# A change to a kernel

A Trainium2 kernel in raw Bass. Each change is traced through the code before it is run; then its result is given, and at the end why.

## The inputs

From the reference program:

~~~python
D_MODEL = 1024
BATCH = 1
SEQ = 2048
DEPTH = 2
MIX_WIDTH = D_MODEL
BRANCH = MIX_WIDTH // 2
GLA_HEADS = 4
GLA_DK = BRANCH // 2 // GLA_HEADS
GLA_DV = BRANCH // GLA_HEADS
GLA_RANK = 16
GLA_TAU = 16.0
GLA_CHUNK = 64
SGU_GROUPS = 4
SGU_CHUNK = 128
SGU_CH = BRANCH // SGU_GROUPS
RET_HEADS = 4
RET_DK = BRANCH // 2 // RET_HEADS
RET_DV = BRANCH // RET_HEADS
RET_CHUNK = 128
ROPE_BASE = 10000.0
POOL_WINDOWS = (2, 4, 8, 16)
POOL_CH = BRANCH // len(POOL_WINDOWS)
DN_ALPHA = (2 * DEPTH) ** 0.25
DN_BETA = (8 * DEPTH) ** -0.25
LN_EPS = 1e-5
EVEN_SIZES = (GLA_HEADS * GLA_DK, GLA_HEADS * GLA_DK, BRANCH, BRANCH, GLA_RANK,
              BRANCH, BRANCH, BRANCH)
ODD_SIZES = (RET_HEADS * RET_DK, RET_HEADS * RET_DK, BRANCH, BRANCH,
             BRANCH, BRANCH)
DEPTH_2 = 1
H_A = 4
DK_A = 128
DV_A = 128
W_A = H_A * DV_A
CONV_W = 4
CHUNK = 64
H_B = 4
R_KV = 128
DV_B = 128
W_B = H_B * DV_B
H_IDX = 8
D_IDX = 64
TOPK_MAX = 256
Q_BLOCK = 128
N_BUCKETS = 32
def setup_inputs(seed=0):
    out = dict(first_inputs(seed))
    for name, value in second_inputs(seed + 1).items():
        if name != "x":
            out[name + "_2"] = value
    return out
def setup_inputs(seed=0):
    import zlib
    import numpy as np
    out = dict(_drawn_inputs(seed))
    spreads = {}
    factors = {'l0_w_a2': 3.321,
     'l0_b_a': 7.945,
     'l0_gla_norm_g': 3.48,
     'l0_sgu_ln_g': 8.0,
     'l0_sgu_ln_b': 8.0,
     'l0_b_s': 5.332,
     'l1_ret_norm_g': 3.554,
     'l1_pool_scale': 7.653,
     'b_ada_2': 4.463,
     'g_gdn_2': 14.971,
     'g_kv_2': 8.0,
     'rel_bias_2': 5.045,
     'g_post_2': 3.889}
    for name, (base, spread) in spreads.items():
        noise = np.random.default_rng([zlib.crc32(name.encode()), seed]).standard_normal(out[name].shape)
        drawn = base * np.exp(spread * noise) if base else spread * noise
        out[name] = __import__('jax').numpy.asarray(drawn.astype(out[name].dtype))
    for name, factor in factors.items():
        out[name] = (out[name] * factor).astype(out[name].dtype)
    return out
~~~

## The kernel

This version passes the check below. Parts that the changes do not touch are left out, as marked.

~~~python
import math
from contextlib import ExitStack
import numpy as np
import concourse.bass as bass
from concourse import mybir
F32 = mybir.dt.float32
BF16 = mybir.dt.bfloat16
I32 = mybir.dt.int32
ALU = mybir.AluOpType
ACT = mybir.ActivationFunctionType
AX = mybir.AxisListType
P = 128
# ... lines 13 to 313 left out
        S = sb("S", [P, 2, P])
# ... lines 315 to 792 left out
        S = sb("S", [P, 2, P])
# ... lines 794 to 1346 left out
        S = sb("S", [P, 4, P])
# ... lines 1348 to 1944 left out
                    nxt.normalise(dve, 0)
                dve.wait_ge(*osq_ready.upto(i))
                dve.tensor_reduce(so[:], osq[:], AX.X, ALU.add).then_inc(*so_ready.inc())
                if not b.last:
                    sums_qk(j)
                dve.wait_ge(*ro_ready.upto(i))
                dve.wait_ge(*gz_ready.upto(i))
                dve.wait_ge(oa_stored.sem, 16 * i + 1)
                for h in range(4):
                    dve.scalar_tensor_tensor(oa[:, h * P:(h + 1) * P], by_head[7][:, h, :], ro[:, h:h + 1], gz[:, h, :],
                                             ALU.mult, ALU.mult).then_inc(*(oa_ready if h == 3 else o).inc())
                if not b.last:
                    for stage in (normalise_qk, copy_kT, mask_products):
                        stage(j)
                else:
                    for n in range(2):
                        dve.wait_ge(*nxt.bias_made.upto(0, n + 1))
                        dve.tensor_copy(nxt.bias[:, 2 * n:2 * n + 2, :].rearrange("p h c -> p (h c)"), bank[(6, 4)[n]][:])\
                           .then_inc(*nxt.bias_ready.inc())
                o.end_block()
            over_pipeline(dve, body)
        @block.gpsimd
        def _(pool):
            o = Order(pool, orders["pool"])
            pool.wait_ge(*shift_ready.upto(0))
            def shift_h(i):
                pool.wait_ge(*hs_ready.upto(i))
                pool.tensor_tensor(hb[:], hb[:], shift_row[:], ALU.add).then_inc(*h_ready.inc())
            def spread_g(i):
                pool.wait_ge(loaded.sem, NSMALL)
                pool.wait_ge(*g_ready.upto(i))
                pool.tensor_tensor(gU[:], over_heads(seg[:, 0, :], 4), spread(g[:], P), ALU.mult).then_inc(*gU_ready.inc())
            def decay_keys(i, p):
                pool.wait_ge(*qkn_ready.upto(i))
                pool.tensor_tensor(kbg[:], kn[:], spread(bg[:], P), ALU.mult).then_inc(*o.inc())
                pool.tensor_tensor(kg[:], kn[:], spread(egc[:, p, 0:4], P), ALU.mult).then_inc(*kg_ready.inc())
            def decay_q(i):
                pool.wait_ge(*qT_ready.upto(i))
                pool.tensor_tensor(qgT[:], qT[:], eG[:], ALU.mult).then_inc(*qg_ready.inc())
            shift_h(0)
            shift_h(1)
            spread_g(0)
            shift_h(2)
            decay_keys(0, 0)
            decay_q(0)
            o.end_block()
            def body(b):
                i, j, p = b.i, b.i + 1, b.p
                pool.wait_ge(*L_ready.upto(i))
                for s in range(5):
                    if s >= 2:
                        pool.wait_ge(*X_made.upto(i, s - 1))
                    pool.tensor_tensor((Lm, Lm2)[s % 2][:], L[:], over_heads(lev[:, s + 1, :], 4), ALU.mult)\
                        .then_inc(*Lm_ready.inc())
                    if s == 1 and not b.last:
                        spread_g(j)
                pool.wait_ge(*zsig_ready.upto(i))
                pool.tensor_tensor(sgz[:], sgz[:], z[:, p, :], ALU.mult).then_inc(*o.inc())
                o.settle()
                pool.tensor_tensor(gz[:], sgz[:].rearrange("p (h t) -> p h t", h=4), over_heads(gdn_row[:], 4), ALU.mult)\
                    .then_inc(*gz_ready.inc())
                if not b.last3:
                    shift_h(b.i + 3)
                if not b.last:
                    decay_keys(j, b.q)
                    decay_q(j)
                if b.last2:
                    nxt.keep_rows(pool, i - BLOCKS + 2)
                o.end_block()
            over_pipeline(pool, body)
IDX_HEADS, IDX_DIM = 8, 64
O_QB, O_CKV, O_IW, O_Z, O_IQ, O_IK = 0, 512, 640, 648, 1160, 1672
S_QB, S_CKV, S_Z, S_IQ, S_IK, S_IW = (DELTA_W + n for n in (0, 512, 640, 1152, 1664, 1728))
SPARSE_W = 1800
SPARSE_PARTS = [[(O_IQ, S_IQ, 512)], [(O_CKV, S_CKV, 128), (O_IK, S_IK, 64), (O_IK + 64, S_IK, 64), (O_IW, S_IW, 8)],
                [(O_QB, S_QB, 512)], [(O_Z, S_Z, 512)]]
TOPK = 256
N_BUCKETS = 32
WIDE = 512
ROUNDS = 14
# ... lines 2025 to 2031 stand in the diff
def mixed_by(scores):
    return 2 * (7 * scores // 16)
class Varied(Signal):
    def __init__(self, sem, counts):
        self.sem, self.counts, self.first = sem, counts, 0
    def upto(self, i, k=None):
        return self.sem, sum(self.counts[:i]) + (self.counts[i] if k is None else k)
class SparseIn:
    def __init__(self, sem, arena, ahead, h_first, rows, g_kv, rel_bias, consts, bias, late, bias_scratch):
        flip_d, late_d, onehot_d = consts
        self.ahead, self.W_in, self.h_first = ahead, ahead.W_in, h_first
        self.hT, self.second, self.bias, self.late, self.scratch = h_first.hT, rows[:, 0, :], bias, late, bias_scratch
        beside = Carve(arena, KT * SPARSE_W)
        self.ikT, self.ckvT, self.ckvr = beside(SEQ), beside(SEQ), beside(BLOCKS, P)
        self.qbT = beside(8, P).rearrange("p (n h) t -> p n h t", n=2)
        self.z, self.catT, self.sgz = beside(2, 512), beside(D), beside(512)
        self.ckv, self.csq, self.cn, self.kv_row = (beside(P) for _ in range(4))
        self.iw, self.css, self.crs = beside(IDX_HEADS), beside(1), beside(1)
        self.sources = (late_d, row(g_kv), onehot_d, flip_d, rel_bias, row(rel_bias[N_BUCKETS - 1], N_BUCKETS))
        made = [3 if i < FIRST_TOPK else 4 for i in range(BLOCKS)]
        self.proj_made, self.proj_ready = Varied(sem("s_proj_made"), made), Varied(sem("s_proj_ready"), made)
        self.crs_ready, self.cn_ready, self.ckvr_ready, self.cT_made, self.cT_ready = (
            Signal(sem("s_" + n)) for n in ("crs", "cn", "ckvr", "cT_made", "cT"))
        self.h1_in, self.tables_in, self.skew_in, self.vec_stored = (
            Signal(sem("s_" + n)) for n in ("h1_in", "tables_in", "skew_in", "vec_stored"))
        self.rb_ready, self.vec_made, self.vec_ready = (Signal(sem("s_" + n)) for n in ("rb", "vec_made", "vec"))
        self.bias_made, self.bias_ready = Signal(sem("s_bias_made"), 2), Signal(sem("s_bias"), 2)
    def borrow(self, a, b):
        self.skew, self.flip = a[:, 0:D], b[:, 0:P]
        self.onehot, self.vec = b[0:N_BUCKETS, P:P + 384], b[0:4, 512:896]
        self.rb, self.rb31 = b[0:N_BUCKETS, 896:900], b[0:N_BUCKETS, 900:904]
    def load_tables(self, eng):
        places = (self.late[:], self.kv_row, self.onehot, self.flip, self.rb, self.rb31)
        for dst, src in zip(places, self.sources):
            eng.dma_start(dst, src).then_inc(self.tables_in.sem, 16)
    def tables(self):
        return self.tables_in.sem, 16 * len(self.sources)
    def load_skew(self, eng):
        eng.wait_ge(*self.vec_ready.upto(0))
        eng.dma_start(self.scratch, self.vec).then_inc(self.vec_stored.sem, 16)
        eng.wait_ge(self.vec_stored.sem, 16)
        for h in range(4):
            src = self.scratch[h]
            src = bass.AP(src.tensor, src.offset, [[1, P], [1, 2 * P]])
            eng.dma_start(self.skew[:, h * 2 * P:(h + 1) * 2 * P], src).then_inc(self.skew_in.sem, 16)
    def made(self, i, c):
        return c + 1 if i >= FIRST_TOPK else c
    def product(self, pe, banks, i, c, tiles):
        out_, source = banks[c % 2], self.second if i == 1 else self.hT
        if 0 in tiles:
            if self.made(i, c) == 1:
                if i == 1:
                    pe.wait_ge(self.h1_in.sem, 16)
                else:
                    pe.wait_ge(self.h_first.h_in.sem, 16 * max(i, 1))
            if i == 0 or (i, c) == (FIRST_TOPK, 0):
                pe.wait_ge(*self.ahead.weights(c))
            if (i, c) == (1, 1):
                pe.wait_ge(*self.proj_ready.upto(0))
            else:
                sem, n = self.proj_ready.upto(i, self.made(i, c))
                if n > 2:
                    pe.wait_ge(sem, n - 2)
        for t in tiles:
            if c == 3:
                for k in (2 * t, 2 * t + 1):
                    m = pe.matmul(out_[:], source[:, k * P:(k + 1) * P], self.W_in[:, k, O_Z:O_Z + 512],
                                  start=(k == 0), stop=(k == KT - 1))
            elif c == 1 and t == 1:
                for k in range(KT):
                    m = pe.matmul(out_[:, P:2 * P + IDX_HEADS], source[:, k * P:(k + 1) * P],
                                  self.W_in[:, k, O_CKV:O_CKV + P + IDX_HEADS], start=(k == 0), stop=(k == KT - 1))
            else:
                a = (O_IQ, O_IK, O_QB)[c] + t * P
                for k in range(KT):
                    m = pe.matmul(out_[:, t * P:(t + 1) * P], self.W_in[:, k, a:a + P], source[:, k * P:(k + 1) * P],
                                  start=(k == 0), stop=(k == KT - 1))
        if tiles[-1] == (1 if c == 1 else 3):
            m.then_inc(*self.proj_made.inc())
    def turn_latent(self, pe, to, i, ident):
# ... lines 2112 to 2155 left out
def sparse_layer(nc, x, w_uv, w_out, consts, gate_row, oa_in, out, own, rows, ident):
    iota_d, halves_d = consts
    with ExitStack() as ctx:
# ... lines 2159 to 2254 left out
        def _(pe):
# ... lines 2256 to 2270 left out
            for i in range(BLOCKS):
                n_pieces = pieces[i]
# ... lines 2273 to 2277 left out
                def logits(h, c):
# ... lines 2279 to 2281 left out
                    n = h * n_pieces + c
# ... lines 2283 to 2288 left out
                def transpose(h, c):
                    n = h * n_pieces + c
# ... lines 2291 to 2296 left out
                def values(h, c):
                    n = h * n_pieces + c
# ... lines 2299 to 2304 left out
                for c in range(n_pieces):
                    logits(0, c)
                for h in range(4):
# ... lines 2308 to 2318 left out
                    lead = min(3, n_pieces) if i >= BLOCKS - 1 else 0
# ... lines 2320 to 2326 left out
                    for c in range(n_pieces):
                        if c + lead < n_pieces:
                            logits(h + 1, c + lead)
                        if c + 1 < n_pieces:
# ... lines 2331 to 2362 left out
                            o = 64 * (h % 2)
                            pe.matmul(bank[IDX_BANKS[m % 4]][:, 0:w], iqT[o:o + 64, h // 2, :], ikT[o:o + 64, a:a + w],
                                      start=True, stop=True).then_inc(*idx_made.inc())
                if i == HELD:
                    pe.wait_ge(*catT_ready.upto(i))
                else:
                    mix(i, 0, EARLY_MIX)
                if FIRST_TOPK <= i + 1 < BLOCKS:
                    pe.wait_ge(*cT_ready.upto(min(i + 2, BLOCKS - 1)))
                    pe.wait_ge(*bad_ready.upto(i + 1))
                    pe.matmul(bank[4][0:1, 0:2], ones[:], bad[:], start=True, stop=True).then_inc(*nbad_made.inc())
                scores = scored[i + 2] if i + 2 < BLOCKS else 0
                mixed = 2 * KT if i == HELD else EARLY_MIX
                if scores:
                    pe.wait_ge(*proj_ready.upto(i + 2, 2))
                    for n in range(0, scores, 4):
                        score(n, n + 4)
                        then = mix_goal(n + 4, scores)
                        mix(i, mixed, then)
                        mixed = max(mixed, then)
                mix(i, mixed, 2 * KT)
        @block.scalar
        def _(act):
            o = Order(act, orders["act"])
            act.preload_act_table_set(TABLES)
            def project(i, c):
                if i < BLOCKS:
                    own.keep(act, o, bank, i, c, eps, iqT)
            def copy_ckvT(i):
                if i < BLOCKS:
                    own.copy_latent(act, bank[4], i)
            def search(j, turn, k):
                n = sum(a + b for a, b in SHARES[:turn]) + SHARES[turn][0] + k
                if k == 0:
                    act.wait_ge(*turn_act.upto(j, turn + 1))
                o.settle()
                act.activation(passed[:, 0:(j + 1) * P], acc[:, 0:(j + 1) * P], ACT.Sign, bias=nmid[:, 0:1],
                               accum_out=excess[:]).then_inc(*o.inc())
                o.settle()
                act.activation(above[:], excess[:], ACT.Sign, bias=few[:, 0:1]).then_inc(*o.inc())
                o.settle()
                act.activation(nmid[:], above[:], ACT.Identity, scale=nsteps[:, n + 1:n + 2], bias=nmid[:, 0:1])\
                   .then_inc(*(turn_dve if k + 1 == SHARES[turn][1] else o).inc())
            def root_rows(i, at):
                act.wait_ge(*y_made.upto(i))
                for half in range(2):
                    act.activation(squares[:, half * 512:(half + 1) * 512], bank[at + half][:], ACT.Square,
                                   accum_out=mss[:, half:half + 1]).then_inc(*(mss_ready if half else o).inc())
                act.wait_ge(*mss_ready.upto(i))
                act.activation(mss[:, 0:1], mss[:, 0:1], ACT.Identity, bias=mss[:, 1:2]).then_inc(*o.inc())
                o.settle()
                act.activation(mrs[:], mss[:, 0:1], ACT.Ln, bias=eps[:, 0:1], scale=1.0 / D).then_inc(*o.inc())
                o.settle()
                act.activation(mrs[:], mrs[:], ACT.Exp, scale=-0.5).then_inc(*mrs_ready.inc())
            act.wait_ge(*eps_ready.upto(0))
            act.wait_ge(*far_ready.upto(0))
            for i in range(BLOCKS):
                n_pieces = pieces[i]
                act.wait_ge(*proj_ready.upto(i))
                if i:
                    act.wait_ge(*gz_ready.upto(i - 1))
                act.activation(sgz[:], z[:, i % 2, :], ACT.Exp, scale=-1.0).then_inc(*o.inc())
                o.settle()
                act.activation(sgz[:], sgz[:], ACT.Ln, bias=1.0).then_inc(*o.inc())
                o.settle()
                act.activation(sgz[:], sgz[:], ACT.Exp, scale=-1.0).then_inc(*zsig_ready.inc())
                for h in range(4):
                    act.wait_ge(*mx_ready.upto(i, h + 1))
                    act.activation(Lg[:, h % 2, 0:(i + 1) * P], Lg[:, h % 2, 0:(i + 1) * P], ACT.Exp, bias=mx[:, h:h + 1],
                                   accum_out=psum_[:, h:h + 1]).then_inc(*exp_ready.inc())
                    if h == 1:
                        project(i + 2, 0)
                        project(i + 2, 1)
                    if h == 3:
                        project(i + 2, 2)
                    for c, (a, w) in enumerate(key_chunks(i)):
                        n = h * n_pieces + c
                        act.wait_ge(*pt_made.upto(i, n + 1))
                        if n >= 4:
                            act.wait_ge(*pv_made.upto(i, n - 3))
# ... lines 2443 to 2451 stand in the diff
                act.wait_ge(*catT_made.upto(i, 1))
                act.activation(catT[:, 0:512], bank[2][:], ACT.Copy).then_inc(*catT_ready.inc())
                act.wait_ge(*pv_made.upto(i))
                act.activation(oT[:], by_head[5], ACT.Copy).then_inc(*oT_ready.inc())
                copy_ckvT(i + 2)
                act.wait_ge(*catT_made.upto(i))
                act.activation(catT[:, 512:1024], bank[3][:], ACT.Copy).then_inc(*catT_ready.inc())
                if FIRST_TOPK <= i + 1 < BLOCKS:
                    act.wait_ge(*chosen.upto(i + 1))
                    act.activation(selb[:, 0:(i + 2) * P], passed[:, 0:(i + 2) * P], ACT.Identity, scale=FAR, bias=far[:, 0:1])\
                       .then_inc(*selb_made.inc())
                project(i + 2, 3)
                def rectify(numbers):
                    for n in numbers:
                        w = score_order(i + 2)[n][0][1]
                        act.wait_ge(*idx_made.upto(i + 2, n + 1))
                        if n >= 4:
                            act.wait_ge(*relu_used.upto(i + 2, n - 3))
                        act.activation(relu[:, n % 4, 0:w], bank[IDX_BANKS[n % 4]][:, 0:w], ACT.Relu).then_inc(*relu_ready.inc())
                scores = scored[i + 2] if i + 2 < BLOCKS else 0
                rectify(range(scores))
                if i != HELD:
                    root_rows(i, 6)
                o.end_block()
        @block.vector
        def _(dve):
            o = Order(dve, orders["dve"])
            dve.memset(eps[:], RMS_EPS).then_inc(*eps_ready.inc())
            dve.memset(ones[:], 1.0).then_inc(*o.inc())
            dve.memset(far[:], -FAR).then_inc(*far_ready.inc())
            def normalise_ckv(i):
                if i < BLOCKS:
                    own.normalise(dve, i)
            dve.wait_ge(loaded.sem, NSMALL)
            def do(instruction):
                instruction.then_inc(*o.inc())
                o.settle()
            do(dve.tensor_copy(selb[:, 0:P], late[:]))
            dve.tensor_copy(lo[:], ones[:]).then_inc(*selb_ready.inc())
            o.end_block()
            def equal_scores(W):
                def step_(instruction, n):
                    instruction.then_inc(branch, 1)
                    dve.wait_ge(branch, n)
                step_(dve.tensor_scalar(work[:, 0:W], acc[:, 0:W], thr[:, 0:1], 0.0, ALU.is_equal, ALU.add, accum_out=equals[:]), 1)
                step_(dve.tensor_tensor(cnt[:], equals[:], cnt[:], ALU.subtract), 2)
                step_(dve.tensor_scalar(cnt[:], cnt[:], 1.0, float(TOPK), ALU.mult, ALU.add), 3)
                step_(dve.tensor_tensor_scan(other[:, 0:W], work[:, 0:W], work[:, 0:W], 0.0, ALU.add, ALU.max), 4)
                step_(dve.scalar_tensor_tensor(work[:, 0:W], other[:, 0:W], cnt[:, 0:1], work[:, 0:W], ALU.is_gt, ALU.mult), 5)
                step_(dve.scalar_tensor_tensor(selb[:, 0:W], work[:, 0:W], -FAR, selb[:, 0:W], ALU.mult, ALU.add), 6)
                dve.sem_clear(branch)
            def general(W):
                dve.tensor_copy(work[:, 0:W], acc[:, 0:W]).then_inc(branch, 1)
                dve.wait_ge(branch, 1)
                dve.sem_clear(branch)
                with dve.Fori(0, TOPK // 8):
                    dve.max(best[:], work[:, 0:W]).then_inc(branch, 1)
                    dve.wait_ge(branch, 1)
                    dve.match_replace(work[:, 0:W], best[:], work[:, 0:W], -3e38).then_inc(branch, 1)
                    dve.wait_ge(branch, 2)
                    dve.sem_clear(branch)
                dve.tensor_tensor(other[:, 0:W], work[:, 0:W], acc[:, 0:W], ALU.is_equal).then_inc(branch, 1)
                dve.wait_ge(branch, 1)
                dve.tensor_scalar_mul(selb[:, 0:W], other[:, 0:W], -FAR).then_inc(branch, 1)
                dve.wait_ge(branch, 2)
                dve.sem_clear(branch)
            def start_search(j):
                W = (j + 1) * P
                last = acc[:, j * P:W]
                do(dve.tensor_reduce(lo[:], acc[:, 0:TOPK], AX.X, ALU.min))
                do(dve.tensor_tensor(last, last, late[:], ALU.add))
                do(dve.tensor_reduce(hi[:], acc[:, 0:W], AX.X, ALU.max))
                do(dve.tensor_tensor(hi[:], hi[:], lo[:], ALU.subtract))
                dve.memset(few[:], W - 2 * TOPK + 1.5).then_inc(*o.inc())
                dve.tensor_scalar(nsteps[:], halves[:], hi[:, 0:1], -1.0, ALU.mult, ALU.mult).then_inc(*o.inc())
                do(dve.tensor_scalar(steps[:], halves[:], hi[:, 0:1], None, ALU.mult))
                do(dve.tensor_tensor(mid[:], lo[:], steps[:, 0:1], ALU.add))
            def search(j, turn):
                W = (j + 1) * P
                if turn:
                    dve.wait_ge(*turn_dve.upto(j, turn))
                    do(dve.tensor_scalar_mul(mid[:], nmid[:], -1.0))
                first = sum(a + b for a, b in SHARES[:turn])
                for n in range(first, first + SHARES[turn][0]):
# ... lines 2536 to 2541 left out
                if SHARES[turn][1]:
                    dve.tensor_scalar_mul(nmid[:], mid[:], -1.0).then_inc(*turn_act.inc())
            def set_aside(j):
                W = (j + 1) * P
                do(dve.tensor_scalar(passed[:, 0:W], acc[:, 0:W], hi[:, 0:1], 0.0, ALU.is_ge, ALU.add, accum_out=cnt[:]))
                do(dve.scalar_tensor_tensor(work[:, 0:W], passed[:, 0:W], -FAR, acc[:, 0:W], ALU.mult, ALU.add))
            def choose(j):
                W = (j + 1) * P
# ... lines 2550 to 2560 left out
            def check_chosen(j):
                W = (j + 1) * P
# ... lines 2563 to 2579 left out
            for i in range(BLOCKS):
                W, n_pieces, j = (i + 1) * P, pieces[i], i + 1
                searched = FIRST_TOPK <= j < BLOCKS
                for h in range(4):
                    lg = Lg[:, h % 2, 0:W]
                    if h >= 2:
                        dve.wait_ge(*pt_made.upto(i, (h - 1) * n_pieces))
                    for c, (a, w) in enumerate(key_chunks(i)):
                        n = h * n_pieces + c
# ... lines 2589 to 2591 left out
                    dve.wait_ge(*lg_read.upto(i, (h + 1) * n_pieces))
# ... lines 2593 to 2603 left out
                if searched:
                    dve.wait_ge(*pt_made.upto(i, 3 * n_pieces))
# ... lines 2606 to 2774 left out
~~~

## The check

Each version is built for the chip and then run in the instruction-level simulator with its race detector on. The run must end, and the outputs must be finite and agree with the reference within bounds. A version can fail by a data race, a semaphore race, a deadlock, NaN or inf, wrong values, a read of memory that it has not written, or a refusal by the build. The simulator fills memory that was never written with NaN and refuses most reads of bytes that still belong to an earlier tile. The race detector takes semaphore waits and drains, with what follows from them, as order. Queue order serves between TensorE's matmuls and transposes, except in the row-tile case below; on another engine it does not order a compute instruction's write after an earlier compute instruction's read, whatever the distance. It also counts as data races, when nothing orders them, two engines on one PSUM bank and 32-partition quadrant, reads included; two matmuls from different row tiles of one tiling mode into one bank and quadrant; and two Pool instructions in which different Q7 cores both read or both write the same 16 partitions, the cores being counted from each operand's start partition. A wait on an engine's compute instruction covers its earlier compute instructions. Most reads of SBUF or PSUM bytes last written under another tensor's name are refused, padding included.

## Change 1, to the kernel above

~~~diff
--- before.py
+++ after.py
@@ -2025,7 +2025,7 @@
 EARLY_MIX = 6
 HELD = BLOCKS - 3
 FIRST_TOPK = TOPK // P
-SHARES = ((1, 2), (2, 2), (2, 2), (3, 0))
+SHARES = ((1, 1), (3, 2), (2, 2), (3, 0))
 FAR = 1e30
 def mix_goal(n, scores):
     return min(2 * KT, EARLY_MIX - (EARLY_MIX - 2 * KT) * n // mixed_by(scores))
@@ -2443,9 +2443,9 @@
                         act.activation(pT[:, n % 4, 0:w // P, :], by_head[6 + n % 2][:, 0:w // P, :], ACT.Copy)\
                            .then_inc(*pt_ready.inc())
                         if FIRST_TOPK <= i + 1 < BLOCKS and SHARES[h][1]:
-                            if c == (n_pieces - 1 if h == 0 else (n_pieces - 1) // 2):
+                            if c == (n_pieces - 1 if h == 0 or SHARES[h][1] == 1 else (n_pieces - 1) // 2):
                                 search(i + 1, h, 0)
-                            if c == n_pieces - 1:
+                            if c == n_pieces - 1 and SHARES[h][1] == 2:
                                 search(i + 1, h, 1)
                 if i == HELD + 1:
                     root_rows(i - 1, 0)
~~~

### Trace

1. Diff, in order.
 - `SHARES` goes from `((1, 2), (2, 2), (2, 2), (3, 0))` to `((1, 1), (3, 2), (2, 2), (3, 0))`. This touches the split of search rounds between Vector and Scalar, the column indices into `steps`/`nsteps`, and the sites raising `turn_act` and `turn_dve`.
 - The condition placing `search(i + 1, h, 0)` gains `or SHARES[h][1] == 1`.
 - The condition placing `search(i + 1, h, 1)` gains `and SHARES[h][1] == 2`.
 - No buffer, bank, shape or semaphore is added.

2. Do the rounds still total `ROUNDS = 14`? Old: 3+4+4+3 = 14. New: 2+5+4+3 = 14. The total is kept.

3. Which round numbers does each side take? Vector's `first` is 0, 2, 7, 11, so its rounds are 0; 2, 3, 4; 7, 8; 11, 12, 13. Scalar's `n = sum(...) + SHARES[turn][0] + k` gives turn 0: 0+1+0 = 1; turn 1: 2+3 = 5, then 6; turn 2: 7+2 = 9, then 10. All of 0 to 13 appear once. Round 2 moved from Scalar to Vector, while turns 2 and 3 start at 7 and 11 as before.

4. Are the column reads in range? Scalar reads `nsteps[:, n + 1:n + 2]` at columns 2, 6, 7, 10, 11. Previously the largest was also 11 (n = 10). `start_search` writes all of `nsteps` from `halves`, so column 2 is filled as it was.

5. How often does Scalar call `search`? For h = 0 the first condition selects c == n_pieces - 1, once; the second call is blocked since `SHARES[0][1]` is 1. With n_pieces = 1 (i = 1), h = 1 has (1-1)//2 = 0, so k = 0 then k = 1 both run at c = 0, in that order. With n_pieces = 4 (i = 15 would be last, but j = 16 is not below BLOCKS; i = 14 applies), h = 1 and 2 run k = 0 at c = 1 and k = 1 at c = 3. h = 3 has zero share and is skipped. `SHARES[h][1] == 1` is false for h = 1, 2, leaving those sites alone.

6. Does turn 0 still release Vector? The final update raises `turn_dve` if `k + 1 == SHARES[turn][1]`: 0+1 == 1, true. Had the second call remained, k+1 = 2 would have raised only `o` and run an extra round 2; the new guard excludes that. `turn_dve` rises once each in turns 0, 1, 2, three per searched block, matching `turn_dve.upto(j, turn)` for turns 1, 2, 3.

7. Does `turn_act` keep its count? Vector raises it once where `SHARES[turn][1]` is nonzero: turns 0, 1, 2. Scalar awaits `upto(j, turn + 1)` = 1, 2, 3 within the block at k == 0. The values match.

8. Could the longer Vector turn 1 form a cycle? Vector adds one round, with no cross-engine wait visible; Scalar waits at the same places, and the k = 0 wait for turn 0 is at the same last piece. The round's body (2536 to 2541) and the Vector call sites are left out, but the handshake edges are the same set.

9. Is `nmid` ordered on Scalar with a single round? `Sign` reads it as bias, `o.settle()` follows, `above` is made, a second settle precedes the `Identity` that rewrites `nmid`. That instruction carries `turn_dve`. Vector waits for it before `tensor_scalar_mul(mid[:], nmid[:], -1.0)`, and only later rewrites `nmid` and raises `turn_act`. Both directions are closed.

10. What of `excess`, `above` and `passed` between turn 0's only round and turn 1's first? The `Identity` reading `above` signals `turn_dve`; Vector's next `turn_act` comes after that wait, and Scalar waits on it before overwriting. A wait on the `Identity` covers the earlier `Sign` instructions too. Ordered.

11. Does the shift change `o` counts harmfully? Scalar raises `o` two times in turn 0 rather than five; Vector gains one round. Counts already differ between searched and unsearched blocks under the same `Order`, and both use its `inc` and `settle`. Its definition is left out.

12. Are the values the same? The threshold sequence is a halving search whose step depends on n, not on the engine. Scalar tests with Sign and `few = W - 2 * TOPK + 1.5`; its half-integer offset keeps integer `excess` from giving a zero sign. The round now on Vector uses Vector's own count, already used for rounds 3 and 4. Final width is unchanged.

13. Weighing: no fault was found. The riskiest access is Vector's read of `nmid` after a one-round Scalar turn, closed by `turn_dve if k + 1 == SHARES[turn][1] else o`. The omitted round body and `Order` remain the residual risk. A pass is forecast.

Verdict before the run: it passes the check (chance of passing: 94 in 100).

### Result

The version passed the check.

## Why change 1 passed

A near version failed with a data race:

~~~text
RaceCondition: Single-core race (core 0)
READ(s_nmid) without proper synchronization with prior op WRITE(s_nmid) which is Activation instruction #1624, but this READ is only synchronized with Activation instructions through #1623.
Prior Instruction I-24378 : ACT Activation wait:S[s_order_act]>=4 out=[dt.float32@s_nmid_set:[[1, 128], [1, 1]]] in=[dt.float32@s_above_set:[[1, 128], [1, 1]], dt.float32@s_nmid_set:[[1, 128], [1, 1]], dt.float32@s_nsteps_set+2:[[15, 128], [1, 1]], 0] func=ActivationFunctionType.Identity  update:S[s_turn_dve]++1
[cut]
~~~

From that version to this one:

~~~diff
--- before.py
+++ after.py
@@ -2444,7 +2444,7 @@
                            .then_inc(*pt_ready.inc())
                         if FIRST_TOPK <= i + 1 < BLOCKS and SHARES[h][1]:
-                            if c == (n_pieces - 1 if h == 0 else (n_pieces - 1) // 2):
+                            if c == (n_pieces - 1 if h == 0 or SHARES[h][1] == 1 else (n_pieces - 1) // 2):
                                 search(i + 1, h, 0)
-                            if c == n_pieces - 1:
+                            if c == n_pieces - 1 and SHARES[h][1] == 2:
                                 search(i + 1, h, 1)
                 if i == HELD + 1:
~~~

The easiest place to break is the end of Scalar's turn 0, now one round long under `SHARES[0]` = (1, 1). The guard `if c == n_pieces - 1 and SHARES[h][1] == 2:` keeps the second `search` out of it.

The last update of a turn, writing `nmid`, raises `turn_dve if k + 1 == SHARES[turn][1] else o`. With a share of 1 that is the k = 0 update, so Scalar's own order semaphore gets no increment from it.

In the near version the second call followed at the same piece. Its `Sign` reads `bias=nmid[:, 0:1]` after only `o.settle()`, and k = 1 has no `turn_act` wait. That settle cannot cover the k = 0 write. The message fits: #1624 is the `Identity` that writes `s_nmid`, reads `s_nsteps_set+2` (n = 1, k = 0) and updates `S[s_turn_dve]++1`, while the reader is ordered only through #1623. The reader is cut off; it is likely that k = 1 `Sign`.

The rule is the checker's: waits and drains give order, and queue order on Scalar did not serve here. With the guard, the next reader of the new `nmid` is Vector, after `dve.wait_ge(*turn_dve.upto(j, turn))`. Turns with a share of 2 signal `o` at k = 0, so their k = 1 read is covered.

On a chip. No chip run of this version is shown, and a pass in the simulator leaves that open.

The trace in hindsight. The forecast was right. Step 6 decided it, tying the single `turn_dve` increment to the new guard; step 9 closed the `nmid` handshake with Vector. Step 6 says a second call "would have raised only `o` and run an extra round 2", which recounts correctly (n = 0 + 1 + 1 = 2), but it omits the `nmid` race that the near run met first. Steps 8, 11 and 12 rested partly on left-out lines: the body of Vector's rounds, its call sites and the definition of `Order`. The pass settles in the simulator the doubts about a cycle, the `o` counts and the checked values.

To carry over. When the number of rounds per turn changes and the last round signals a different semaphore, check that no further call in that turn reads its result behind a settle that no longer covers the write.
